# A change to a kernel

A Trainium2 kernel in raw Bass. Each change is traced through the code before it is run; then its result is given, and at the end why.

## The inputs

From the reference program:

~~~python
D_MODEL = 2048
BATCH = 1
SEQ = 256
DEPTH = 1
N_Q_HEADS = 16
N_KV_HEADS = 4
Q_GROUP = N_Q_HEADS // N_KV_HEADS
HEAD_DIM = 128
WINDOW = 128
BLOCK = 128
ATTN_WIDTH = N_Q_HEADS * HEAD_DIM
KV_WIDTH = N_KV_HEADS * HEAD_DIM
SSM_WIDTH = D_MODEL // 2
SSM_GROUP = 16
SSM_GROUPS = SSM_WIDTH // SSM_GROUP
SSM_STATE = 64
DT_MIN = 1e-3
DT_MAX = 1e-1
PEER_HEADS = 8
N_KEYS = 128
N_EXPERTS = N_KEYS * N_KEYS
PEER_QDIM = 256
PEER_HALF = PEER_QDIM // 2
PEER_TOPK = 16
PEER_TOKEN_BLOCK = 128
RMS_EPS = 1e-6
IN_WIDTH = ATTN_WIDTH + 2 * KV_WIDTH + SSM_WIDTH + 2 * D_MODEL
IN_SPLITS = (ATTN_WIDTH, ATTN_WIDTH + KV_WIDTH, ATTN_WIDTH + 2 * KV_WIDTH,
             ATTN_WIDTH + 2 * KV_WIDTH + SSM_WIDTH,
             ATTN_WIDTH + 2 * KV_WIDTH + SSM_WIDTH + D_MODEL)
DEPTH_2 = 2
GRID_W = 64
CTX_LEN = 256
Q_BLOCK = 128
ROPE_THETA = 10000.0
EPS = 1e-6
ALPHA = (2 * DEPTH_2) ** 0.25
BETA = (8 * DEPTH_2) ** -0.25
N_EVEN = (DEPTH_2 + 1) // 2
N_ODD = DEPTH_2 // 2
def setup_inputs(seed=0):
    out = dict(first_inputs(seed))
    for name, value in second_inputs(seed + 1).items():
        if name != "x":
            out[name + "_2"] = value
    return out
def setup_inputs(seed=0):
    import zlib
    import numpy as np
    out = dict(_drawn_inputs(seed))
    spreads = {}
    factors = {'mix_norm_g': 4.524,
     'q_norm_g': 8.0,
     'k_norm_g': 8.0,
     'attn_sink': 5.251,
     'ssm_a_re': 8.0,
     'ssm_b_re': 3.213,
     'ssm_b_im': 3.174,
     'ssm_c_re': 3.206,
     'ssm_c_im': 3.2,
     'ffn_norm_g': 3.051,
     'ctx_2': 8.0,
     'c_ctx_2': 4.546,
     'b_mod_2': 8.0,
     'a_q_norm_2': 8.0,
     'a_w_qb_2': 8.0,
     'a_kv_norm_2': 8.0,
     'a_w_kvb_2': 4.862,
     'c_w_in_2': 3.08,
     'c_q_norm_2': 8.0,
     'c_k_norm_2': 8.0,
     'c_w_out_2': 2.977}
    for name, (base, spread) in spreads.items():
        noise = np.random.default_rng([zlib.crc32(name.encode()), seed]).standard_normal(out[name].shape)
        drawn = base * np.exp(spread * noise) if base else spread * noise
        out[name] = __import__('jax').numpy.asarray(drawn.astype(out[name].dtype))
    for name, factor in factors.items():
        out[name] = (out[name] * factor).astype(out[name].dtype)
    return out
~~~

## The kernel

This version passes the check below. Parts that the changes do not touch are left out, as marked.

~~~python
from contextlib import ExitStack
import concourse.bass as bass
from concourse import mybir
import numpy as np
F32 = mybir.dt.float32
F32R = mybir.dt.float32r
U32 = mybir.dt.uint32
ALU = mybir.AluOpType
ACT = mybir.ActivationFunctionType
AX = mybir.AxisListType.X
P = 128
T = 256
D = 2048
KC = D // P
# ... lines 15 to 22 left out
ALPHA = float(4 ** 0.25)
# ... lines 24 to 37 left out
G0, N0, A0 = {}, {}, {}
# ... lines 39 to 58 left out
NVEC = (_v + 7) // 8 * 8
# ... lines 60 to 68 left out
class Tile:
    def __init__(self, phase, j, i=None, per=0, dper=None, acc=1, skip=0):
        self.i, self.gs = i, per
        self.ns = per if dper is None else dper
        g0 = G0[phase] + j + skip
        self.slot, self.g0 = g0 % RING, g0
        pat = MIXED.get(phase, [True])
        jd = sum(pat[t % len(pat)] for t in range(j + skip))
        self.n0 = N0[phase] + jd
        self.par = self.n0 % 2
        self.a0 = A0[phase] + (4 * jd if phase.startswith("mla") else jd)
    def loaded(self):
        return at(16 * (self.g0 // RING + 1), self.i, 16 * self.gs // RING)
    def done(self):
        return at(self.g0 + 1, self.i, self.gs)
    def bank(self):
        return self.a0 % 4
    def bank_free(self):
        return at(self.a0 // 4 + 1, self.i, self.ns // 4)
    def next(self):
        t = Tile.__new__(Tile)
        t.i, t.gs, t.ns, t.n0 = self.i, self.gs, self.ns, self.n0 + 1
        t.g0 = DENSE_AT[t.n0] if t.n0 < NDENSE else None
        t.slot = t.g0 % RING if t.g0 is not None else None
        t.par = t.n0 % 2
        return t
class Sig:
    def __init__(self, eng, sem):
        self.eng, self.sem, self.n, self.i, self.per, self.start = eng, sem, 0, None, 0, 0
    def inc(self, ins):
        ins.then_inc(self.sem, 1)
        self.n += 1
        return ins
    def now(self):
        return at(self.n, self.i, self.per)
    def link(self, ins):
        self.inc(ins)
        self.eng.wait_ge(self.sem, self.now())
class Loop:
# ... lines 108 to 115 left out
    def __exit__(self, *a):
        if a[0] is None:
            for s, per in self.sigs.items():
                assert s.n - s.start == per, (s.sem, s.n - s.start, per)
                s.n, s.i = s.start + per * self.times, None
        return self.f.__exit__(*a)
def build(nc, stream, vecs, consts, x_in, ctx_in, ssm_b, ssm_c, subkeys, out):
    es = ExitStack()
    with es:
# ... lines 125 to 127 left out
        def place(name, shape, dt, off):
            n = int(np.prod(shape[1:])) * 4
            assert base + off + n <= top, (name, off + n, top - base)
            mem[name] = nc.alloc_sbuf_tensor_at(name, shape, dt, offset=base + off)
            return mem[name]
        K = 1024
# ... lines 134 to 140 left out
        mods = place("mods", [P, 2, 48, 2], F32, o + 1792)
        Dd = (base + o + 1792 + 768 + 191) // 256 * 256 + 64 - base
# ... lines 143 to 157 left out
        cs = small[:, 32:64].rearrange("p (k s) -> p k s", s=2)
# ... lines 159 to 203 left out
        N2 = 2 * T
        xc = place("xc", [P, KC, T], F32, Dd + 16 * K)
        h2_hi = place("h2_hi", [P, KC, N2], F32R, Dd + 32 * K)
        h2_lo = place("h2_lo", [P, KC, N2], F32R, Dd + 64 * K)
        hm = place("hm", [P, KC, N2], F32, Dd + 96 * K)
        mx = place("mx", [P, KC, N2], F32, Dd + 96 * K)
        XX = place("XX", [P, KC, N2], F32, Dd)
# ... lines 211 to 213 left out
        lsq = place("lsq", [P, 2, N2], F32, CT)
        lrt = place("lrt", [P, 2, N2], F32, CT + 4 * K)
        cvc = place("cvc", [P, N2], F32, CT + 8 * K)
        cvu = place("cvu", [P, 2, T + 8], F32, CT + 10 * K)
        cva = place("cva", [P, N2], F32, CT)
        cvg = place("cvg", [P, N2], F32, CT + 2 * K)
        lh = place("lh", [P, 8, N2], F32R, Dd + 32 * K)
        ll = place("ll", [P, 8, N2], F32R, Dd + 48 * K)
        qn = place("qn", [P, 4, N2], F32, Dd + 64 * K)
        kn = place("kn", [P, 4, N2], F32, Dd + 72 * K)
        vn = place("vn", [P, 4, N2], F32, Dd + 80 * K)
        mrt = place("mrt", [P, 2, N2], F32, Dd + 88 * K)
        mst = place("mst", [P, 2, 16], F32, Dd + 92 * K)
# ... lines 227 to 235 stand in the diff
        csp = place("csp", [P, KC, 32], F32, Dd)
        mtmp = place("mtmp", [P, 512], F32, Dd + 2 * K)
        modf = mods[:].rearrange("p l m s -> p (l m s)")
        x_save = nc.dram_tensor("x_save", [P, KC, T], F32).ap()
        g_out = nc.dram_tensor("g_out", [8, P, 32, 64], F32).ap()
        def xt(a, n=1):
            return XX[:, a:a + n, T:N2]
# ... lines 243 to 247 left out
        def md(layer, part, k, seq):
            return mods[:, layer, 16 * part + k, seq:seq + 1]
        def mdd(layer, part, k, seq):
            return mods[:, layer, bass.ds(k + 16 * part, 1), seq]
        def V(name, c=0, n=1):
            a = VEC[name][0] + c
            return vec[:, a:a + n]
        def Vd(name, c):
            return vec[:, bass.ds(c + VEC[name][0], 1)]
        def C(name, a=0, b=None):
            s, n = CONST[name]
            return cst[:, s + a:s + (n if b is None else b)]
        banks = es.enter_context(nc.psum_tensor("banks", [P, 8, 512], F32))
        def bank(b, n=512, a=0):
            return banks[:, b, a:a + n]
        sems = {}
        def S(name):
            if name not in sems:
                sems[name] = es.enter_context(nc.semaphore(name))
            return sems[name]
# ... lines 268 to 270 left out
        acc_free = [S(f"acc_free{b}") for b in range(4)]
        HALF = BLK // 2
        def hi_split(act, t):
            if t.g0 is None:
                return
            act.wait_ge(tile_loaded[t.slot], t.loaded())
            if t.n0 >= 2:
                act.wait_ge(mm_done, at(DENSE_AT[t.n0 - 2] + 1, t.i, t.gs))
            for h in range(2):
                s = slice(h * HALF, (h + 1) * HALF)
                act.copy(w_hi[:, t.par, s], ring[:, t.slot, s]).then_inc(hi_done, 1)
        def lo_split(eng, t, h):
# ... lines 283 to 286 left out
            eng.tensor_tensor(w_lo[:, t.par, s], ring[:, t.slot, s], w_hi[:, t.par, s].bitcast(F32),
                              ALU.subtract).then_inc(lo_done[h], 1)
# ... lines 289 to 291 left out
        def dense(pe, t, xh, xl, n=T, b=None, before={}):
            if b is None:
                b = t.bank()
                pe.wait_ge(acc_free[b], t.bank_free())
            pe.wait_ge(lo_done[1], at(t.n0 + 1, t.i, t.ns))
            for k in range(BLK):
                if k in before:
                    before[k]()
                if k == HALF:
                    pe.wait_ge(lo_done[0], at(t.n0 + 1, t.i, t.ns))
                for w, x in ((w_hi, xh), (w_lo, xh), (w_hi, xl)):
                    m = pe.matmul(bank(b, n), w[:, t.par, k], x(k), start=(k == 0 and w is w_hi and x is xh),
                                  stop=(k == BLK - 1 and x is xl))
            m.then_inc(mm_done, 1)
# ... lines 306 to 311 left out
        def dense_slot(c0, v):
            return Tile("mix", MIX * c0 + mix_at(v, 0))
        def gate_banks(n):
            b = 2 * (n % 4)
            return banks[:, b:b + 2, :].rearrange("p b (t r) -> p (b t) r", r=P)
        def of_group(n, i, s):
# ... lines 318 to 323 stand in the diff
            for q in range(2):
                sp.dma_start(X[:, 8 * q:8 * q + 8], x_in[:, 8 * q:8 * q + 8]).then_inc(S(f"x_in{q}"), 16)
            for r in range(RING):
                sp.dma_start(ring[:, r], stream[r]).then_inc(tile_loaded[r], 16)
            with sp.Fori(1, NTILES // RING, 1) as i:
                for r in range(RING):
                    sp.wait_ge(mm_done, (i - 1) * RING + (r + 1))
                    sp.dma_start(ring[:, r], stream[i * RING + r]).then_inc(tile_loaded[r], 16)
# ... lines 332 to 337 stand in the diff
            act.dma_start(vec[:], vecs).then_inc(S("in_ready"), 16)
            act.dma_start(cst[:, 0:2 * P], consts[:, 0:2 * P]).then_inc(S("in_ready"), 16)
            act.dma_start(cst[:, 2 * P:], consts[:, 2 * P:]).then_inc(S("cst_in"), 16)
            def norm_square(r, q, n, dst):
                act.activation(dst, X[:, q:q + n], ACT.Square).then_inc(S("sq_ready"), 1)
            def norm_root(r, n):
                act.wait_ge(S("sum_done"), n + 4 * r)
                act.activation(rs[:, 0], bank(6, T), ACT.Sqrt, bias=V("eps"), scale=1.0 / D)\
                    .then_inc(S("root"), 1)
            def sqrt_table():
                act.activation(small[:, 8:9], V("eps"), ACT.Sqrt)
            act.wait_ge(S("in_ready"), 32)
            sqrt_table()
# ... lines 351 to 358 left out
            def split_hi(src, dst, ready, done, n=4, w=4, b0=0):
                for q in range(n):
                    if ready is not None:
                        act.wait_ge(ready, q + 1 + b0)
                    act.copy(dst[:, w * q:w * q + w], src[:, w * q:w * q + w]).then_inc(done, 1)
# ... lines 364 to 367 left out
            def tables(c0):
                act.wait_ge(S("phs_ready"), c0 + 1)
                act.activation(tab[c0 % 2][:], ph[:, 0:2], ACT.Sin, scale=TURN).then_inc(S("tab_ready"), 1)
            for j in range(8):
                hi_split(act, Tile("u", j).next())
                if j == 0:
                    act.activation(cs[:], V("cvec", 0, 32).rearrange("p (k s) -> p k s", s=2), ACT.Silu)\
                        .then_inc(S("cs_ready"), 1)
                    act.activation(s5w[:, 0], V("ssm_ls", 0, 64), ACT.Exp).then_inc(S("s5_act"), 1)
                if j == 2:
                    act.wait_ge(S("s5_dve"), 1)
                    act.activation(s5_r, s5w[:, 1], ACT.Exp).then_inc(S("s5_act"), 1)
                    act.activation(s5w[:, 6:8], s5w[:, 4:6], ACT.Sin, scale=TURN).then_inc(S("s5_act"), 1)
# ... lines 381 to 384 left out
            def mod_out(b):
                act.wait_ge(mm_done, Tile("mix", MIX * (b // 3) + mix_at((1, 4, 7)[b % 3], 1)).done())
                act.copy(mtmp[:], bank(7)).then_inc(S("mod_out"), 1)
            def mod_back(b):
                act.wait_ge(S("mod_turned"), b + 1)
                act.copy(modf[:, 8 * b:8 * b + 8], bank(7, 8)).then_inc(S("mod_read"), 1)
# ... lines 391 to 399 left out
            def gelu(c0):
                act.wait_ge(S("y_ready"), c0 + 1)
# ... lines 402 to 431 left out
            act.dma_start(C("nd"), consts[:, _nd:_nd + 512]).then_inc(S("back"), 16)
            gelu(7)
            def squares(g):
# ... lines 435 to 437 left out
                act.activation(sq5[:, 1:5], qku[:, 4 * g:4 * g + 4], ACT.Square).then_inc(S("sq5_ready"), 1)
# ... lines 439 to 461 left out
            def o_hi(q):
                act.wait_ge(S("o_ready"), 4 * q + 4)
                act.copy(h_hi[:, 4 * q:4 * q + 4], qku[:, 4 * q:4 * q + 4]).then_inc(S("o_hi_done"), 1)
            for h in range(HEADS):
# ... lines 466 to 470 left out
                act.activation(st[:, 6:8], st[:, 2:4], ACT.Exp, bias=V("sink", h)).then_inc(S("exp_done"), 1)
                hi_split(act, t.next())
                act.wait_ge(S("ptr_done"), h + 1)
                act.copy(prt[:], bank(6)).then_inc(S("prt_ready"), 1)
# ... lines 475 to 486 left out
            for j in range(KC):
                hi_split(act, Tile("attno", j).next())
                act.wait_ge(S("merged_ready"), j + 1)
                act.copy(m_hi[:, j], gates[:, j]).then_inc(S("m_hi_done"), 1)
# ... lines 491 to 533 left out
            act.sem_inc(S("acts_done"), 1)
            def gates_low(n, i=None, s=0):
# ... lines 536 to 538 left out
                for t in range(8):
                    act.activation(g_lo[:, n % 2, t], oh1[:, n % 2, t].bitcast(F32), ACT.Copy,
                                   scale=gp[:, 1, tokens(n, i, s, t, 1)].bitcast(F32))
                act.activation(g_hi[:, n % 2, 7], oh1[:, n % 2, 7].bitcast(F32), ACT.Copy,
                               scale=gp[:, 0, tokens(n, i, s, 7, 1)].bitcast(F32)).then_inc(S("g_lo_ready"), 1)
# ... lines 544 to 572 left out
            act.dma_start(C("rm"), consts[:, CONST["rm"][0]:CONST["rm"][0] + 1024]).then_inc(S("back"), 16)
            act.dma_start(C("rg"), consts[:, CONST["rg"][0]:CONST["rg"][0] + 512]).then_inc(S("back"), 16)
# ... lines 575 to 593 left out
            def mixer_in_hi(n, seqs):
                for q in range(4):
                    act.wait_ge(S("hm_ready"), q + 1 + 4 * n)
                    act.copy(h2_hi[:, 4 * q:4 * q + 4], hm[:, 4 * q:4 * q + 4]).then_inc(S("hm_hi"), 1)
# ... lines 598 to 601 left out
            for k in range(8):
                if k >= 2:
                    act.wait_ge(S("lsum_done"), k - 1)
                act.activation(lsq[:, k % 2], lat[:, k], ACT.Square).then_inc(S("lsq_ready"), 1)
# ... lines 606 to 610 left out
            with act.Fori(0, 8, 1) as i:
# ... lines 612 to 616 left out
                act.copy(cvc[:], bank(tc.bank())).then_inc(S("cvc_ready"), 1)
# ... lines 618 to 627 left out
            for q in range(4):
                act.copy(lh[:, 2 * q:2 * q + 2], lat[:, 2 * q:2 * q + 2]).then_inc(S("lh_done"), 1)
            def m_exp(n):
# ... lines 631 to 637 left out
                for b in range(2):
                    m_ = act.activation(msc[:, 2, b * T:(b + 1) * T], bank(6, T, b * T), ACT.Exp,
                                        bias=mst[:, n % 2, 2 + b:3 + b], accum_out=mst[:, n % 2, 6 + b:7 + b])
                m_.then_inc(S("mexp_done"), 1)
            def mx_high(q):
                if q == 2:
                    act.wait_ge(S("mpv_read"), 4)
                act.copy(h2_hi[:, 4 * q:4 * q + 4], mx[:, 4 * q:4 * q + 4]).then_inc(S("mx_hi"), 1)
            for hh in range(2):
# ... lines 647 to 660 left out
                for n in range(4 * hh, 4 * hh + 4):
                    act.wait_ge(S("mtr_done"), n + 1)
                    for b in range(2):
                        act.copy(mpt[:, b], bank(b)).then_inc(S("mpt_act"), 1)
# ... lines 665 to 668 left out
            def act_out(name, layer, n):
                act.wait_ge(S("mixed"), 1 + layer)
                src = mx if layer == 0 else q1
                for q in range(0 if layer else 3, 4):
                    act.copy(h2_hi[:, 4 * q:4 * q + 4, 0:n], src[:, 4 * q:4 * q + 4]).then_inc(S("mx_hi"), 1)
                if layer == 0:
                    act.wait_ge(S("x_saved"), 16)
                    act.dma_start(XX[:, :, 0:T], x_save).then_inc(S("xx_loaded"), 16)
# ... lines 677 to 703 stand in the diff
                act.activation(xt(0, 2), k1[:, j].rearrange("p (a t) -> p a t", a=2), ACT.Square)\
                    .then_inc(S("ksq_ready"), 1)
                act.wait_ge(S("ksum_done"), j + 1)
                act.activation(xt(2, 2), bank(4).rearrange("p (a t) -> p a t", a=2), ACT.Sqrt, bias=V("eps"),
                               scale=1.0 / P).then_inc(S("kroot"), 1)
            for j in range(4):
                hi_split(act, Tile("k1", j).next())
            for j in range(4):
                hi_split(act, Tile("v1", j).next())
                k_head_act(j)
            def q_square(h):
# ... lines 715 to 718 left out
                act.activation(head_slot(h, SQ), bank(t.bank(), T), ACT.Square).then_inc(S("qsq_ready"), 1)
# ... lines 720 to 737 left out
            hi_split(act, Tile("attn1", 0).next())
            gate_silu(0)
            for h in range(HEADS):
                for b in range(2):
                    act.wait_ge(S("h1max_ready"), 2 * h + b + 1)
                    act.activation(xt(2 * b, 2), bank(4 + b).rearrange("p (a t) -> p a t", a=2), ACT.Exp,
                                   bias=st[:, b:b + 1], accum_out=st[:, 4 + b:5 + b]).then_inc(S("h1exp_done"), 1)
                if h + 1 < HEADS:
                    hi_split(act, Tile("attn1", h + 1).next())
                    gate_silu(h + 1)
# ... lines 748 to 756 stand in the diff
                for q in range(2):
                    c = slice(4 * q, 4 * q + 4)
                    pool.wait_ge(S("h_hi_done"), 4 * r + q + 1)
                    pool.tensor_tensor(h_lo[:, c], ht[:, c], h_hi[:, c].bitcast(F32), ALU.subtract)\
                        .then_inc(S("h_pool"), 1)
            lo_split(pool, Tile("u", 0), 0)
            norm_lo(0)
# ... lines 764 to 831 left out
            with pool.Fori(0, 8, 1) as i:
                for j in range(4):
                    lo_split(pool, Tile("conv", j, i, 4).next(), 0)
            with pool.Fori(0, 2, 1) as i:
                for j in range(4):
                    lo_split(pool, Tile("agate", j, i, 4).next(), 0)
            for hh in range(2):
                for j in range(4 - hh):
                    lo_split(pool, Tile(f"mla{hh}", j).next(), 0)
# ... lines 841 to 846 stand in the diff
                with pool.Fori(0, cnt, 1) as i:
                    for j in range(4):
                        lo_split(pool, Tile(ph_, j, i, 4).next(), 0)
            for j in range(4):
                lo_split(pool, Tile("cout", 12 + j).next(), 0)
        @block.vector
        def _(dve):
            chain = Sig(dve, S("dve_chain"))
            for b in range(4):
                dve.sem_inc(acc_free[b], 1)
            dve.wait_ge(S("in_ready"), 32)
            chain.link(dve.tensor_scalar(small[:, 0:1], V("qg"), float(P) ** -0.5, None, ALU.mult))
            chain.link(dve.tensor_scalar(small[:, 9:10], V("cqn"), float(P) ** -0.5, None, ALU.mult))
# ... lines 860 to 863 left out
            def decay():
# ... lines 865 to 874 left out
                dve.tensor_tensor(W(5), W(9), W(8), ALU.subtract).then_inc(S("s5_dve"), 1)
# ... lines 876 to 945 left out
            for j in range(8):
# ... lines 947 to 953 left out
                if j == 1:
# ... lines 955 to 957 left out
                    dve.tensor_copy(csp[:, :, 0:2], cs[:]).then_inc(S("csp_ready"), 1)
# ... lines 959 to 965 left out
            dve.sem_inc(S("u_ready"), 1)
# ... lines 967 to 971 left out
            for tt in range(2):
                t = Tile("v", tt)
                dve.tensor_copy(v_tok[:, tt], bank(t.bank())).then_inc(acc_free[t.bank()], 1)
                dve.sem_inc(acc_free[Tile("v", 2 + tt).bank()], 1)
# ... lines 976 to 979 left out
            def demod(u):
# ... lines 981 to 987 left out
                dve.tensor_tensor(crossed, src, r[:, 1:2].to_broadcast([P, 2, T]), ALU.mult).then_inc(S("bu_free"), 1)
            def mix_add(u):
                dve.wait_ge(S("bu_free"), u + 1)
                dve.tensor_tensor(crossed[:, 1], td[:, 0], crossed[:, 1], ALU.add)
                dve.tensor_tensor(crossed[:, 0], td[:, 1], crossed[:, 0], ALU.subtract).then_inc(S("td_ready"), 1)
# ... lines 993 to 1196 left out
            def scale(n, i=None, s=0):
# ... lines 1198 to 1214 left out
            def up_dve(half):
                with Loop(dve, 16, {}) as i:
                    for j in range(4):
# ... lines 1218 to 1223 left out
                        dve.tensor_tensor(wp_lo[:, j % 2], ab[:, i * 4 + j], wp_hi[:, j % 2].bitcast(F32),
                                          ALU.subtract).then_inc(S("wp_ready"), 1)
# ... lines 1226 to 1233 left out
            for k in range(16):
# ... lines 1235 to 1237 left out
                dve.wait_ge(acc_free[t.bank()], t.bank_free() + 1)
# ... lines 1239 to 1248 left out
            def mixer_in(n, xs):
                for q in range(4):
                    for k in range(4 * q, 4 * q + 4):
                        for s_ in range(2):
                            m = dve.tensor_scalar(hm[:, k, s_ * T:(s_ + 1) * T], xs(k, s_), md(n, 1, k, s_),
                                                  md(n, 0, k, s_), ALU.mult, ALU.add)
                    m.then_inc(S("hm_ready"), 1)
                for q in range(4):
                    s_ = slice(4 * q, 4 * q + 4)
                    dve.wait_ge(S("hm_hi"), q + 1 + 4 * n)
                    dve.tensor_tensor(h2_lo[:, s_], hm[:, s_], h2_hi[:, s_].bitcast(F32), ALU.subtract)\
                        .then_inc(S("h2_ready"), 1)
            mixer_in(0, lambda k, s_: (X, xc)[s_][:, k])
            dve.wait_ge(S("x_saved"), 16)
            for j in range(9):
# ... lines 1264 to 1268 left out
                dve.sem_inc(S("lat_read"), 1)
# ... lines 1270 to 1283 left out
            dve.sem_inc(S("lat_normed"), 1)
            dve.sem_inc(S("cv_done"), 1)
            with Loop(dve, 8, {chain: 6}) as i:
# ... lines 1287 to 1294 left out
                dve.sem_inc(acc_free[tc.bank()], 1)
                dve.sem_inc(acc_free[tu.bank()], 1)
# ... lines 1297 to 1303 left out
                dve.sem_inc(acc_free[tb.bank()], 1)
                dve.wait_ge(S("cvg_ready"), at(1, i, 1))
                dve.sem_inc(acc_free[tg.bank()], 1)
                L(dve.tensor_tensor(mx[:, i], cva[:], cvg[:], ALU.mult))
                dve.sem_inc(S("cv_done"), 1)
# ... lines 1309 to 1311 left out
            for q in range(4):
                dve.wait_ge(S("lh_done"), q + 1)
                s_ = slice(2 * q, 2 * q + 2)
# ... lines 1315 to 1338 left out
            for hh in range(2):
# ... lines 1340 to 1347 left out
                if hh == 0:
                    for m in range(4):
                        dve.wait_ge(S("swap_done"), m + 2)
                        rotate(qr[:, m], bank(4 + m % 2), "rm", N2, N2, mrt[:, 0])
                        dve.sem_inc(S("qr_ready"), 1)
# ... lines 1353 to 1363 left out
            dve.sem_inc(S("mixed"), 1)
            def dve_out(name, layer, n):
                src = mx if layer == 0 else q1
                for q in range(4):
                    dve.wait_ge(S("mx_hi"), q + 1 + 4 * layer)
                    s_ = slice(4 * q, 4 * q + 4)
# ... lines 1370 to 1416 stand in the diff
                dve.wait_ge(mm_done, t.done())
                dve.tensor_copy(k1[:, j], bank(t.bank())).then_inc(acc_free[t.bank()], 1)
            def k_norm_dve(j):
                dve.wait_ge(S("kroot"), j + 1)
                L(dve.reciprocal(xt(4, 2), xt(2, 2)))
                dve.scalar_tensor_tensor(xt(6), k1[:, j, 0:T], V("ckn"), xt(4), ALU.mult, ALU.mult)\
                    .then_inc(S("kn_ready"), 1)
                L(dve.scalar_tensor_tensor(k1[:, j, T:N2], k1[:, j, T:N2], V("ckn"), xt(5), ALU.mult, ALU.mult))
                dve.wait_ge(S("kn_ready"), j + 1)
            def rope_dve(nrm, swapped, a, b, final):
                L(dve.tensor_tensor(a, swapped, C("rg", T, 2 * T), ALU.mult))
                L(dve.tensor_tensor(b, nrm, C("rg", 0, T), ALU.mult))
                return dve.tensor_tensor(final, a, b, ALU.add)
            def k_rope_dve(j):
                dve.wait_ge(S("kswap_done"), j + 1)
                rope_dve(xt(6), bank(5, T), xt(7), xt(8), k1[:, j, 0:T]).then_inc(S("k_done"), 1)
# ... lines 1433 to 1466 left out
            dve.sem_inc(S("h1_ready"), 1)
# ... lines 1468 to 1490 left out
            dve.sem_inc(S("mixed"), 1)
            dve_out("cout", 1, T)
        @block.tensor
        def _(pe):
# ... lines 1495 to 1503 left out
            for j in range(8):
                dense(pe, Tile("u", j), xh1, xl1, before={} if j else h_waits(0))
            def bu(u):
# ... lines 1507 to 1512 left out
                s_ = slice(32 * j, 32 * j + 32)
# ... lines 1514 to 1517 left out
            for j in range(4):
                t = Tile("v", j)
                wait_weights(pe, t)
                for tt in range(2):
                    o = Tile("v", tt)
                    if j == 0:
                        pe.wait_ge(acc_free[o.bank()], o.bank_free())
# ... lines 1525 to 1545 left out
            def ssm_out(u):
# ... lines 1547 to 1549 left out
                if v == 0 and c0:
                    pe.wait_ge(S("y_ready"), c0)
# ... lines 1552 to 1557 left out
            for u in range(UNITS):
# ... lines 1559 to 1563 left out
                for n, is_dense in enumerate(SLOTS[v]):
                    t = Tile("mix", MIX * c0 + mix_at(v, n))
                    if is_dense:
                        d = t.n0 - N0["mix"]
                        if d < 2:
                            pe.wait_ge(acc_free[d], A0["gate"] // 4 + 1)
# ... lines 1570 to 1639 left out
            for j in range(KC):
                dense(pe, Tile("wout", j), xm_hi, xm_lo,
                      before={4 * n: m_wait(4 * n + 4) for n in range(4)} if j == 0 else {})
# ... lines 1643 to 1671 left out
            pe.sem_inc(S("gate_mm"), 2)
# ... lines 1673 to 1717 left out
            def xh2(k): return h2_hi[:, k]
            def xl2(k): return h2_lo[:, k]
            pe.wait_ge(S("h2_ready"), 4)
# ... lines 1721 to 1723 left out
            pe.matmul(bank(5), C("perm_m"), rk[:], start=True, stop=True).then_inc(S("swap_done"), 1)
# ... lines 1725 to 1734 left out
            def m_scores(n):
                hp = slice(64 * (n % 2), 64 * (n % 2) + 64)
                for b in range(4):
# ... lines 1738 to 1742 left out
                    mm = pe.matmul(o_, qr[hp, n // 2, qt], rk[hp, ks], start=False, stop=True)
                    if b != 2:
                        mm.then_inc(S("msc_done"), 1)
            def m_turn(n):
# ... lines 1747 to 1750 left out
                for kc in range(2):
                    for b in range(2):
                        mm = pe.transpose(bank(2, P, kc * T + b * P),
                                          msc[:, 2, b * T + kc * P:b * T + (kc + 1) * P], C("ident"))
                mm.then_inc(S("mtr_done"), 1)
            def m_values(n):
# ... lines 1757 to 1759 left out
                for kc in range(4):
                    if kc % 2 == 0:
                        pe.wait_ge(S("mpt_act"), 2 * n + kc // 2 + 1)
                    mm = pe.matmul(bank(3, T), vn[:, kc, v_], mpt[:, kc // 2, kc % 2 * T:(kc % 2 + 1) * T],
                                   start=(kc == 0), stop=(kc == 3))
                mm.then_inc(S("mpv_done"), 1)
                pe.wait_ge(S("mpt_dve"), n + 1)
                for kc in range(2):
                    mm = pe.matmul(bank(3, T, T), vn[:, 2 + kc, v_], mpt[:, 2, kc * T:(kc + 1) * T],
                                   start=(kc == 0), stop=(kc == 1))
                mm.then_inc(S("mpv_done"), 1)
            pe.wait_ge(S("ll_done"), 4)
            for hh in range(2):
                if hh:
                    pe.wait_ge(S("mpv_read"), 4)
                for j in range(4 - hh):
# ... lines 1776 to 1778 left out
                    for m in range(4):
                        a = t.a0 + m
                        pe.wait_ge(acc_free[a % 4], a // 4 + 1)
                        for kc in range(4):
                            for n, (w, x) in enumerate(((w_hi, lh), (w_lo, lh), (w_hi, ll))):
                                f = dict(start=(kc + n == 0), stop=(kc == 3 and n == 2))
                                if j == 2:
                                    mm = pe.matmul(bank(a % 4), x_tok(lh if n < 2 else ll, c0 + kc, m),
                                                   w[:, t.par, 4 * kc:4 * kc + 4], **f)
                                else:
                                    mm = pe.matmul(bank(a % 4), w[:, t.par, 4 * kc + m], x[:, c0 + kc], **f)
                    mm.then_inc(mm_done, 1)
# ... lines 1791 to 1794 left out
                if hh == 0:
                    for m in range(4):
                        if m >= 2:
                            pe.wait_ge(S("qr_ready"), m - 1)
                        pe.matmul(bank(4 + m % 2), C("perm_m"), qr[:, m], start=True, stop=True)\
# ... lines 1800 to 1803 left out
                    if n % 4 < 3:
                        m_scores(n + 1)
                    m_turn(n)
                    m_values(n)
            def pe_out(name, layer, n):
                if layer:
                    pe.wait_ge(S("mx_ready"), 8)
# ... lines 1811 to 1832 stand in the diff
                for tt in range(4):
                    o = Tile("v1", tt)
                    if j == 0:
                        pe.wait_ge(acc_free[o.bank()], o.bank_free())
                    for c in range(4):
                        for n, (x, w) in enumerate(((h2_hi, w_hi), (h2_hi, w_lo), (h2_lo, w_hi))):
# ... lines 1839 to 1841 left out
            def k_sum(j):
                pe.wait_ge(S("ksq_ready"), j + 1)
                pe.matmul(bank(4), C("ones"), xt(0, 2), start=True, stop=True).then_inc(S("ksum_done"), 1)
            def k_swap(j):
                pe.wait_ge(S("kn_ready"), j + 1)
                pe.matmul(bank(5, T), C("perm_g"), xt(6), start=True, stop=True).then_inc(S("kswap_done"), 1)
# ... lines 1848 to 1900 left out
def lay_out(inp):
# ... lines 1902 to 1945 left out
    V = np.zeros((P, NVEC), f)
# ... lines 1947 to 2029 left out
~~~

## The check

Each version is built for the chip and then run in the instruction-level simulator with its race detector on. The run must end, and the outputs must be finite and agree with the reference within bounds. A version can fail by a data race, a semaphore race, a deadlock, NaN or inf, wrong values, a read of memory that it has not written, or a refusal by the build. The simulator fills memory that was never written with NaN and refuses most reads of bytes that still belong to an earlier tile. The race detector takes semaphore waits and drains, with what follows from them, as order. Queue order serves between TensorE's matmuls and transposes, except in the row-tile case below; on another engine it does not order a compute instruction's write after an earlier compute instruction's read, whatever the distance. It also counts as data races, when nothing orders them, two engines on one PSUM bank and 32-partition quadrant, reads included; two matmuls from different row tiles of one tiling mode into one bank and quadrant; and two Pool instructions in which different Q7 cores both read or both write the same 16 partitions, the cores being counted from each operand's start partition. A wait on an engine's compute instruction covers its earlier compute instructions. Most reads of SBUF or PSUM bytes last written under another tensor's name are refused, padding included.

## Change 1, to the kernel above

~~~diff
--- before.py
+++ after.py
@@ -227,9 +227,11 @@
         qr = place("qr", [P, 4, N2], F32, Dd)
         msc = place("msc", [P, 3, N2], F32, Dd + 8 * K)
         mpt = place("mpt", [P, 3, N2], F32, CT)
+        acc = place("acc", [P, 2, N2], F32, Dd + 96 * K)
+        lns = place("lns", [P, 4, N2], F32, Dd + 100 * K)
         lnm = place("lnm", [P, N2], F32, Dd + 112 * K)
         lnr = place("lnr", [P, 2, N2], F32, Dd + 114 * K)
-        lns = place("lns", [P, 2, 4, N2], F32, Dd + 96 * K)
+        hmr = place("hmr", [P, 4, N2], F32, Dd + 118 * K)
         k1 = place("k1", [P, KVH, N2], F32, Dd + 96 * K)
         v1 = place("v1", [P, 4, N2], F32, Dd + 104 * K)
         q1 = place("q1", [P, HEADS, T], F32, Dd + 112 * K)
@@ -318,6 +320,7 @@
             return lambda c: at(n + c, i, s)
         def tokens(n, i, s, a=0, m=8):
             return slice(8 * n + a, 8 * n + a + m) if i is None else bass.ds(i * 8 * s + 8 * n + a, m)
+        CENTER = {5: (0, 1), 6: (2, 3), 7: (4, 5), 8: (6, 7), 9: (8, 9), **{k: (k,) for k in range(10, 16)}}
         block = es.enter_context(nc.Block())
         @block.sync
         def _(sp):
@@ -332,6 +335,10 @@
             for g in range(NTILES // RING * RING, NTILES):
                 sp.wait_ge(mm_done, g - RING + 1)
                 sp.dma_start(ring[:, g % RING], stream[g]).then_inc(tile_loaded[g % RING], 16)
+            for q in range(4):
+                sp.wait_ge(S("out_ready"), 4 * q + 4)
+                sp.dma_start(out[:, 4 * q:4 * q + 4], XX[:, 4 * q:4 * q + 4, 0:T]).then_inc(S("stored"), 16)
+            sp.wait_ge(S("stored"), 64)
         @block.scalar
         def _(act):
             chain = Sig(act, S("act_chain"))
@@ -677,27 +684,51 @@
                     act.dma_start(XX[:, :, T:N2], ctx_in).then_inc(S("xx_loaded"), 16)
                     act.wait_ge(S("xx_loaded"), 32)
                 for q in range(4):
-                    x = XX[:, 4 * q:4 * q + 4, 0:n]
-                    act.activation(x, x, ACT.Copy, scale=ALPHA).then_inc(S("xx_scaled"), 1)
-                with act.Fori(0, 4 if layer == 0 else 3, 1) as i:
-                    for j in range(4):
-                        hi_split(act, Tile(name, j, i, 4).next())
-                if layer:
-                    for j in range(4):
-                        hi_split(act, Tile(name, 12 + j).next())
-                act.wait_ge(S("ln_sum"), 1 + layer)
-                act.activation(lnm[:, 0:n], bank(6, n), ACT.Copy, scale=1.0 / D).then_inc(S("ln_mean"), 1)
-                for q in range(4):
-                    act.wait_ge(S("ln_cent"), q + 1 + 4 * layer)
-                    if q >= 2:
-                        act.wait_ge(S("ln_sqsum"), q - 1 + 4 * layer)
-                    act.activation(lns[:, q % 2, :, 0:n], XX[:, 4 * q:4 * q + 4, 0:n], ACT.Square)\
-                        .then_inc(S("ln_sq"), 1)
-                act.wait_ge(S("ln_sqsum"), 4 + 4 * layer)
-                act.activation(lnr[:, 0, 0:n], bank(7, n), ACT.Sqrt, bias=V("eps"), scale=1.0 / D)\
-                    .then_inc(S("ln_root"), 1)
+                    if layer == 0:
+                        x = XX[:, 4 * q:4 * q + 4, 0:n]
+                        m = act.activation(x, x, ACT.Copy, scale=ALPHA)
+                    else:
+                        for k in range(4 * q, 4 * q + 4):
+                            x = XX[:, k, 0:n]
+                            m = act.activation(x, x, ACT.Identity, bias=V("lnb", k), scale=V("lng", k))
+                    m.then_inc(S("xx_scaled"), 1)
+                def square(i):
+                    act.wait_ge(S("ln_cent"), 16 * layer + i + 1)
+                    if i >= 4:
+                        act.wait_ge(S("ln_sqadd"), 15 * layer + max(1, i - 4))
+                    act.activation(lns[:, i % 4, 0:n], XX[:, i, 0:n], ACT.Square).then_inc(S("ln_sq"), 1)
+                def mean(r, count):
+                    act.wait_ge(S("ln_sum"), 3 * layer + r + 1)
+                    act.activation(lnm[:, 0:n], bank(6, n), ACT.Copy, scale=1.0 / count).then_inc(S("ln_mean"), 1)
+                for k in range(16):
+                    hi_split(act, Tile(name, k).next())
+                    if k == 5:
+                        mean(0, 4 * P)
+                    for i in CENTER.get(k - 1, ()):
+                        square(i)
+                    if k == 14:
+                        sqrt_table()
+                square(15)
+                mean(1, D)
+                act.wait_ge(S("ln_acc"), 4 + 4 * layer)
+                act.activation(lnr[:, 0, 0:n], lnr[:, 0, 0:n], ACT.Sqrt, bias=V("eps")).then_inc(S("ln_root"), 1)
             act_out("aout", 0, N2)
-            mixer_in_hi(1, 2)
+            def next_in(k):
+                act.wait_ge(S("ln_done"), k + 1)
+                if k >= 4:
+                    act.wait_ge(S("h2_pool") if k % 2 == 0 else S("h2_ready"), (k - 4) // 2 + 1 + 4 * (k % 2))
+                for s_ in range(2):
+                    m = act.activation(hmr[:, k % 4, s_ * T:(s_ + 1) * T], XX[:, k, s_ * T:(s_ + 1) * T], ACT.Identity,
+                                       bias=md(1, 0, k, s_), scale=md(1, 1, k, s_))
+                chain.inc(m)
+            def next_hi(k):
+                act.wait_ge(chain.sem, k + 1)
+                act.copy(h2_hi[:, k], hmr[:, k % 4]).then_inc(S("hm_hi"), 1)
+            next_in(0)
+            for k in range(16):
+                if k < 15:
+                    next_in(k + 1)
+                next_hi(k)
             def k_head_act(j):
                 t = Tile("k1", j)
                 act.wait_ge(acc_free[t.bank()], t.a0 // 4 + 2)
@@ -748,9 +779,10 @@
                 act.wait_ge(S("h1tr_done"), h + 1)
                 act.copy(xt(4, 2), bank(6).rearrange("p (a t) -> p a t", a=2)).then_inc(S("h1pt_act"), 1)
             act_out("cout", 1, T)
-            act.wait_ge(S("out_ready"), 4)
-            act.dma_start(out, XX[:, :, 0:T]).then_inc(S("stored"), 16)
-            act.wait_ge(S("stored"), 16)
+            for k in range(16):
+                act.wait_ge(S("ln_done"), 16 + k + 1)
+                x = XX[:, k, 0:T]
+                act.activation(x, x, ACT.Identity, bias=V("lnb", 16 + k), scale=V("lng", 16 + k)).then_inc(S("out_ready"), 1)
         @block.gpsimd
         def _(pool):
             def norm_lo(r):
@@ -841,6 +873,10 @@
             with pool.Fori(0, 4, 1) as i:
                 for j in range(4):
                     lo_split(pool, Tile("aout", j, i, 4).next(), 0)
+            for k in range(0, 16, 2):
+                pool.wait_ge(S("hm_hi"), 4 + k + 1)
+                pool.tensor_tensor(h2_lo[:, k], hmr[:, k % 4], h2_hi[:, k].bitcast(F32), ALU.subtract)\
+                    .then_inc(S("h2_pool"), 1)
             for j in range(8):
                 lo_split(pool, Tile("k1", j).next(), 0)
             for ph_, cnt in (("q1", 4), ("attn1", 4), ("cout", 3)):
@@ -1370,47 +1406,84 @@
                     dve.tensor_tensor(h2_lo[:, s_, 0:n], src[:, s_], h2_hi[:, s_, 0:n].bitcast(F32), ALU.subtract)\
                         .then_inc(S("mx_ready"), 1)
                 dve.wait_ge(S("xx_scaled"), 4 + 4 * layer)
-                def step(j, i, k):
-                    t = Tile(name, j, i, 4)
+                def center(i):
+                    x = XX[:, i, 0:n]
+                    dve.tensor_tensor(x, x, lnm[:, 0:n], ALU.subtract).then_inc(S("ln_cent"), 1)
+                def add_centred(i):
+                    dve.wait_ge(S("ln_cent"), 16 * layer + i + 1)
+                    if i:
+                        L(dve.tensor_tensor(acc[:, 0, 0:n], XX[:, 0, 0:n] if i == 1 else acc[:, 0, 0:n], XX[:, i, 0:n],
+                                            ALU.add))
+                def add_square(i):
+                    dve.wait_ge(S("ln_sq"), 16 * layer + i + 1)
+                    if i == 0:
+                        return
+                    m = dve.tensor_tensor(acc[:, 1, 0:n], lns[:, 0, 0:n] if i == 1 else acc[:, 1, 0:n],
+                                          lns[:, i % 4, 0:n], ALU.add)
+                    m.then_inc(S("ln_sqadd"), 1)
+                    dve.wait_ge(S("ln_sqadd"), 15 * layer + i)
+                for k in range(16):
+                    t = Tile(name, k)
                     lo_split(dve, t.next(), 1)
                     dve.wait_ge(mm_done, t.done())
                     for s_ in range(n // T):
                         x = XX[:, k, s_ * T:(s_ + 1) * T]
-                        gcol = md(layer, 2, k, s_) if i is None else mdd(layer, 2, k, s_)
-                        m = dve.scalar_tensor_tensor(x, bank(t.bank(), T, s_ * T), gcol, x, ALU.mult, ALU.add)
+                        m = dve.scalar_tensor_tensor(x, bank(t.bank(), T, s_ * T), md(layer, 2, k, s_), x, ALU.mult, ALU.add)
                     m.then_inc(acc_free[t.bank()], 1)
-                with dve.Fori(0, 4 if layer == 0 else 3, 1) as i:
-                    for j in range(4):
-                        step(j, i, i * 4 + j)
-                if layer:
-                    for j in range(4):
-                        step(12 + j, None, 12 + j)
-                for b in range(4):
-                    e = A0[name] + 16 - 4 + b
-                    dve.wait_ge(acc_free[e % 4], e // 4 + 2)
-                dve.sem_inc(S("z_ready"), 1)
-                dve.wait_ge(S("ln_mean"), 1 + layer)
-                for q in range(4):
-                    x = XX[:, 4 * q:4 * q + 4, 0:n]
-                    dve.tensor_tensor(x, x, lnm[:, 0:n].unsqueeze(1).to_broadcast([P, 4, n]), ALU.subtract)\
-                        .then_inc(S("ln_cent"), 1)
+                    dve.wait_ge(acc_free[t.bank()], t.bank_free() + 1)
+                    if 0 < k < 4:
+                        L(dve.tensor_tensor(acc[:, 0, 0:n], XX[:, 0, 0:n] if k == 1 else acc[:, 0, 0:n], XX[:, k, 0:n],
+                                            ALU.add))
+                    if k == 3:
+                        dve.sem_inc(S("ln_acc"), 1)
+                    if k == 5:
+                        dve.wait_ge(S("ln_mean"), 2 * layer + 1)
+                    for i in CENTER.get(k, ()):
+                        center(i)
+                    for i in CENTER.get(k - 1, ()):
+                        add_square(i)
+                    for i in CENTER.get(k, ()):
+                        add_centred(i)
+                dve.sem_inc(S("ln_acc"), 1)
+                add_square(15)
+                dve.sem_inc(S("ln_acc"), 1)
+                dve.wait_ge(S("ln_mean"), 2 * layer + 2)
+                L(dve.tensor_tensor(lnr[:, 0, 0:n], lnm[:, 0:n], lnm[:, 0:n], ALU.mult))
+                dve.wait_ge(S("ln_sum"), 3 * layer + 3)
+                dve.scalar_tensor_tensor(lnr[:, 0, 0:n], bank(7, n), 1.0 / D, lnr[:, 0, 0:n], ALU.mult, ALU.subtract)\
+                    .then_inc(S("ln_acc"), 1)
                 dve.wait_ge(S("ln_root"), 1 + layer)
                 L(dve.reciprocal(lnr[:, 1, 0:n], lnr[:, 0, 0:n]))
-                for q in range(4):
-                    for k in range(4 * q, 4 * q + 4):
-                        x = XX[:, k, 0:n]
-                        m = dve.scalar_tensor_tensor(x, x, V("lng", 16 * layer + k), lnr[:, 1, 0:n], ALU.mult, ALU.mult)
-                    L(m)
-                    for k in range(4 * q, 4 * q + 4):
-                        x = XX[:, k, 0:n]
-                        m = dve.tensor_scalar(x, x, V("lnb", 16 * layer + k), None, ALU.add)
-                    if layer:
-                        m.then_inc(S("out_ready"), 1)
-                    else:
-                        L(m)
+                def shift(k):
+                    x = XX[:, k, 0:n]
+                    chain.inc(dve.tensor_tensor(x, x, lnm[:, 0:n], ALU.subtract))
+                    return chain.now()
+                def lo_odd(k):
+                    dve.wait_ge(S("hm_hi"), 4 + k + 1)
+                    dve.tensor_tensor(h2_lo[:, k], hmr[:, k % 4], h2_hi[:, k].bitcast(F32), ALU.subtract)\
+                        .then_inc(S("h2_ready"), 1)
+                ahead = shift(0)
+                for k in range(16):
+                    shifted = ahead
+                    if k < 15:
+                        ahead = shift(k + 1)
+                    dve.wait_ge(chain.sem, shifted)
+                    x = XX[:, k, 0:n]
+                    dve.tensor_tensor(x, x, lnr[:, 1, 0:n], ALU.mult).then_inc(S("ln_done"), 1)
+                    if layer == 0 and k >= 4 and k % 2 == 0:
+                        lo_odd(k - 3)
+                if layer == 0:
+                    lo_odd(13)
+                    lo_odd(15)
+            sc, sh = mods[:, 1, 16:32], mods[:, 1, 0:16]
+            both = lambda name: V(name, 0, 16).unsqueeze(2).to_broadcast([P, 16, 2])
+            L(dve.tensor_tensor(cs, sc, both("lnb"), ALU.mult))
+            L(dve.tensor_tensor(sh, sh, cs, ALU.add))
+            L(dve.tensor_tensor(sc, sc, both("lng"), ALU.mult))
+            for name in ("lng", "lnb"):
+                L(dve.tensor_scalar(V(name, 0, 16), V(name, 0, 16), ALPHA, None, ALU.mult))
             dve_out("aout", 0, N2)
-            mixer_in(1, lambda k, s_: XX[:, k, s_ * T:(s_ + 1) * T])
-            dve.wait_ge(S("h2_ready"), 8)
+            dve.wait_ge(S("h2_ready"), 12)
             for j in range(4):
                 t = Tile("k1", j)
                 lo_split(dve, t.next(), 1)
@@ -1811,22 +1884,23 @@
                 xh, xl = (lambda k: h2_hi[:, k, 0:n]), (lambda k: h2_lo[:, k, 0:n])
                 def x_wait(q):
                     return lambda: pe.wait_ge(S("mx_ready"), q + 1)
+                def acc_sum(r, b, a):
+                    pe.wait_ge(S("ln_acc"), 4 * layer + r + 1)
+                    pe.matmul(bank(b, n), C("ones"), acc[:, a, 0:n], start=True, stop=True).then_inc(S("ln_sum"), 1)
                 for j in range(16):
                     dense(pe, Tile(name, j), xh, xl, n,
                           before={4 * q: x_wait(q) for q in range(4)} if j + layer == 0 else {})
-                pe.wait_ge(S("z_ready"), 1 + layer)
-                for k in range(16):
-                    mm = pe.matmul(bank(6, n), C("ones"), XX[:, k, 0:n], start=(k == 0), stop=(k == 15))
-                mm.then_inc(S("ln_sum"), 1)
-                for q in range(4):
-                    pe.wait_ge(S("ln_sq"), q + 1 + 4 * layer)
-                    for k in range(4):
-                        mm = pe.matmul(bank(7, n), C("ones"), lns[:, q % 2, k, 0:n], start=(q + k == 0), stop=(q + k == 6))
-                    mm.then_inc(S("ln_sqsum"), 1)
+                    if j == 4:
+                        acc_sum(0, 6, 0)
+                pe.wait_ge(S("ln_mean"), 2 * layer + 1)
+                acc_sum(1, 6, 0)
+                acc_sum(2, 7, 1)
+            def next_wait(k):
+                sem, c = (S("h2_ready"), 4) if k % 2 else (S("h2_pool"), 0)
+                return lambda: pe.wait_ge(sem, c + k // 2 + 1)
             pe_out("aout", 0, N2)
-            pe.wait_ge(S("h2_ready"), 8)
             for j in range(4):
-                dense(pe, Tile("k1", j), xh2, xl2, N2)
+                dense(pe, Tile("k1", j), xh2, xl2, N2, before={} if j else {k: next_wait(k) for k in range(16)})
             def v1_tile(j):
                 t = Tile("v1", j)
                 wait_weights(pe, t)
~~~

### Trace

1. Hunks in order.
- Placement: `acc` 96-100K, `lns` 100-108K, `lnm` 112-114K, `lnr` 114-118K, `hmr` 118-126K, all above Dd.
- `CENTER`: maps a dense step to the tiles centred in it.
- SP: four output stores wait on `out_ready`.
- ACT `act_out`: layer 1 rescales with Identity; `square`, `mean`, `ln_sqadd`, `ln_acc`, bank 6.
- ACT `next_in`/`next_hi`: `hmr`, `act_chain`, `hm_hi`. The tail of ACT applies the last gain and bias.
- Pool: even `h2_lo` tiles, `h2_pool`.
- DVE: centring, two running sums, variance, `shift`, `lo_odd`, folding of `lng`/`lnb` into `mods`.
- PE: three `acc_sum` matmuls and per-k waits in the first k1 dense.

2. Is the mathematics the same? Step k=3 leaves the sum of tiles 0..3, that is 512 features; `mean(0, 4 * P)` divides by 512. Any provisional centre c is allowed if the residual is removed. `acc[:,0]` then holds the sum of all 16 centred tiles, and `mean(1, D)` gives residual m. DVE forms m², then `bank(7)/D - m²`, which is the variance. `shift` subtracts m and the multiply applies the reciprocal root. CENTER covers 0,1 at 5, up to 8,9 at 9, then 10..15 once each. This holds.

3. Is the gain folded correctly? The old input was (z·lng+lnb)·sc+sh. The new code sets cs=sc·lnb, sh+=cs, sc*=lng, each by `L`. `next_in` uses bias `md(1,0)` and scale `md(1,1)`, matching. `lng` and `lnb` then take ALPHA, and layer 1 computes z·ALPHA·lng+ALPHA·lnb, the old scaled residual. The final pass uses columns 16+k, unscaled. ACT reads the new `mods` only after `ln_done`, which follows the links. The shapes [P,16,2] agree with `cs`. Any other late user of small 32:64 is in left-out lines.

4. Memory reuse. `acc` lies over `mx`, which DVE reads in `dve_out`. Can the k=1 write pass that read? The reads increment `mx_ready`; PE waits for all four in dense 0, and DVE waits for its `mm_done`. ACT's reads of `mx` are covered by `mx_hi`. `lnm` and `hmr` come later still. In layer 1, `lnm` covers part of `q1`, whose readers are ordered by `mx_hi`, `mx_ready` and matmul completion. k1's first write into old `acc`/`lns` follows a dense that waited for all of `h2_ready` and `h2_pool`. Every read range of the aliases is first written under the new name.

5. Running sums. After each epilogue `acc_free` is waited at `bank_free()+1`, so XX[k] has landed. At k=3 the linked add is complete, then `ln_acc`=1. PE reads it after dense 4. Does DVE overwrite it meanwhile? Its next write, `add_centred(1)` at k=5, follows `ln_mean`≥1, hence `ln_sum`. For i=0 nothing is added; i=1 starts from XX[0]+XX[1], with `ln_cent`≥2. The final `ln_acc`=2 lets PE read the finished sum, and bank 6 is free because PE waits `ln_mean`≥1. Layer 1 offsets are 4, 3 and 2, equal to the increments of `ln_acc`, `ln_sum` and `ln_mean` per layer.

6. Squares. Slot is i%4. i=4 reuses slot 0, read by `add_square(1)`, value 1: `max(1,0)`=1. i=5 reuses slot 1, also value 1. i=7 needs 3; i=15 needs 11. `add_square` for i=1..15 increments 15 times, so layer 1's base 15 is right. Each add waits for its own completion. XX centred values read by ACT are released by `ln_sq` before `shift` writes them.

7. Can the loop block? ACT k=5 does hi_split of tile 6 (needs tile 4 finished), then `mean(0)`. PE has issued `acc_sum` after dense 4 with `ln_acc` from DVE k=3. DVE at k=5 centres 0,1. ACT k=6 squares 0,1 after splitting tile 7; DVE k=6 adds those. At k=10 ACT wants `ln_sqadd`≥5 for i=9, given at DVE k=8. At k=15 ACT squares 14, centred at DVE k=14, and `square(15)` follows. No cycle.

8. Variance end. `ln_acc`=3 follows `add_square(15)`; PE fills bank 7; DVE waits `ln_sum`≥3, then raises `ln_acc` to 4; ACT takes the root in place. Does second `lnm` overwrite a pending read? `ln_sum`≥2 follows every `ln_cent`, so no. Banks 6 and 7 have one engine at a time. ACT and DVE reading PSUM are legal; Pool touches only SBUF.

9. Handover to k1. `hm_hi` starts at 4, `h2_ready` at 4. `next_in(4)` wants `h2_pool`≥1, tile 0; `next_in(5)` wants `h2_ready`≥5, tile 1; `next_in(15)` wants 10, tile 11. DVE at k=4 runs `lo_odd(1)`, needing `next_hi(1)`, which queues after `next_in(2)` with `ln_done`≥3. At k=14, `lo_odd(11)` needs `next_in(12)`: `ln_done`≥13 and `h2_pool`≥5, tile 8. `lo_odd(13)` needs `next_in(14)`, `ln_done` 15. All are available. PE waits 5 at k=1 and 12 at k=15; pool 1..8 for even k.

10. ACT read-after-write on `hmr`: `next_hi(k)` waits `chain.sem` ≥ k+1, an absolute count. Is the count zero before `next_in(0)`? No printed ACT line increments `act_chain`, though the object existed before; left-out ACT lines could. If they did, the wait would be vacuous and a race would follow. That cannot be read here. DVE's `shift` uses `chain.now()`, so its base is safe.

11. Output. ACT increments `out_ready` 16 times, SP waits 4, 8, 12, 16, each before storing those tiles, then `stored`≥64, the full total of four stores. The removed `z_ready` and `ln_sqsum` waits have no remaining user in the printed lines. `sqrt_table()` only rewrites a scratch column.

12. Weighing: all printed counts and orders close. The riskiest access is ACT's copy from `hmr`, closed by `act.wait_ge(chain.sem, k + 1)` provided the chain starts at zero; otherwise a data race is the likely failure. The forecast is a pass.

Verdict before the run: it passes the check (chance of passing: 70 in 100).

### Result

The version passed the check. It also gave the right result on a Trainium2 chip.

## Why change 1 passed

A near version failed with a data race:

~~~text
RaceCondition: Single-core race (core 0)
WRITE(XX_111) without proper synchronization with prior op READ(XX_111) which is Activation instruction #1840, but this WRITE is only synchronized with Activation instructions through #1839.
Prior Instruction I-2809 : ACT Activation wait:S[y_ready]>=1 out=[dt.float32@hmr_134_set:[[2048, 128], [1, 256]]] in=[dt.float32@XX_111_set:[[8192, 128], [1, 256]], dt.float32@mods_55_set+96:[[192, 128], [1, 1]], dt.float32@mods_55_set+128:[[192, 128], [1, 1]], 0] func=ActivationFunctionType.Identity 
[cut]
~~~

From that version to this one:

~~~diff
--- before.py
+++ after.py
@@ -715,5 +715,5 @@
             act_out("aout", 0, N2)
             def next_in(k):
-                act.wait_ge(S("y_ready"), k + 1)
+                act.wait_ge(S("ln_done"), k + 1)
                 if k >= 4:
                     act.wait_ge(S("h2_pool") if k % 2 == 0 else S("h2_ready"), (k - 4) // 2 + 1 + 4 * (k % 2))
@@ -781,5 +781,5 @@
             act_out("cout", 1, T)
             for k in range(16):
-                act.wait_ge(S("y_ready"), 16 + k + 1)
+                act.wait_ge(S("ln_done"), 16 + k + 1)
                 x = XX[:, k, 0:T]
                 act.activation(x, x, ACT.Identity, bias=V("lnb", 16 + k), scale=V("lng", 16 + k)).then_inc(S("out_ready"), 1)
@@ -1470,5 +1470,5 @@
                     dve.wait_ge(chain.sem, shifted)
                     x = XX[:, k, 0:n]
-                    dve.tensor_tensor(x, x, lnr[:, 1, 0:n], ALU.mult).then_inc(S("y_ready"), 1)
+                    dve.tensor_tensor(x, x, lnr[:, 1, 0:n], ALU.mult).then_inc(S("ln_done"), 1)
                     if layer == 0 and k >= 4 and k % 2 == 0:
                         lo_odd(k - 3)
~~~

The fragile place is the handover of `XX` tiles from DVE to ACT. `next_in(k)` may read tile k only after DVE's final multiply, and only `act.wait_ge(S("ln_done"), k + 1)` says so. The wait is absolute, so it needs a semaphore that starts at zero. In the printed code only that multiply raises `ln_done`: 16 times per layer. `next_in` therefore waits for 1 to 16 and the output pass for 17 to 32.

The near version used `y_ready`, a name that the earlier SSM stage already owns: `gelu(c0)` waits for it at `c0 + 1`, and `gelu(7)` is called. The count had thus reached at least 8 before `act_out`, so `S[y_ready]>=1` was already met. Instruction I-2809 (ACT Identity into `hmr_134_set`) could read `XX` tile 0 before DVE had finished it.

The message says that the write is ordered only through Activation #1839, while this read is #1840. The writer is not named; likely it is DVE's `shift(0)` or the multiply of tile 0, ordered through `ln_root`, the ACT instruction before it.

The deciding rule comes from the code and the message: S(name) returns the same semaphore for the same name, and a wait for a count that earlier increments already reached does not order the waiter after a later increment.

The trace in hindsight. The forecast was right. Step 9 came nearest, with its recounted waits on `ln_done`, `h2_pool` and `h2_ready`; steps 5 to 8 close the sums and squares. The trace never asked whether `ln_done` was a fresh name with a zero start, which is what the near run turns on; step 10 asked exactly that for `act_chain` only. Step 12 ranked the `hmr` copy as riskiest, while the near run broke at the `XX` read. Step 10 rested on left-out ACT lines and step 3 left open other late users of `small[:, 32:64]`; the pass shows no race or wrong value from either in this program.

To carry over. When a change adds absolute waits on a semaphore fetched by name, search the whole kernel for earlier uses of that name and confirm that its count is zero, or add the base.
